# A change to a kernel

A Trainium2 kernel in raw Bass. Each change is traced through the code before it is run; then its result is given, and at the end why.

## The inputs

From the reference program:

~~~python
D_MODEL = 1024
BATCH = 1
SEQ = 512
DEPTH = 1
DEC_BATCH = 1
DEC_SEQ = 32
PAST_LEN = 256
CHUNK = 64
N_META = 16
D_CONV = D_MODEL
CONV_K = 31
N_HEADS = 16
HEAD_DIM = D_MODEL // N_HEADS
D_ATTN = N_HEADS * HEAD_DIM
D_FF = 4 * D_MODEL
Q_BLOCK = 128
EPS = 1e-6
ATTN_SCALE = HEAD_DIM ** -0.5
OFF_Q = 2 * D_CONV
OFF_K = OFF_Q + D_ATTN
OFF_V = OFF_K + D_ATTN
OFF_G = OFF_V + D_ATTN
D_IN = OFF_G + 2 * D_MODEL
kernel_name = "stickbreak_conformer_hybrid_step"
_drawn_inputs = setup_inputs
def setup_inputs(seed: int = 0) -> dict:
    key = jax.random.key(seed)
    ks = jax.random.split(key, 20)
    nrm = jax.random.normal
    f32 = jnp.float32
    return {
        "x_prompt": nrm(ks[0], (BATCH, SEQ, D_MODEL), f32),
        "x_sample": nrm(ks[1], (DEC_BATCH, DEC_SEQ, D_MODEL), f32),
        "cache_k": nrm(ks[2], (DEPTH, DEC_BATCH, PAST_LEN, N_HEADS, HEAD_DIM), f32),
        "cache_v": nrm(ks[3], (DEPTH, DEC_BATCH, PAST_LEN, N_HEADS, HEAD_DIM), f32),
        "cache_conv": 0.5 * nrm(ks[4], (DEPTH, DEC_BATCH, CONV_K - 1, D_CONV), f32),
        "meta": nrm(ks[5], (N_META, D_MODEL), f32),
        "g_mix": 1.0 + 0.1 * nrm(ks[6], (DEPTH, D_MODEL), f32),
        "w_in": nrm(ks[7], (DEPTH, D_MODEL, D_IN), f32) * D_MODEL ** -0.5,
        "w_dw": nrm(ks[8], (DEPTH, CONV_K, D_CONV), f32) * CONV_K ** -0.5,
        "b_dw": 0.02 * nrm(ks[9], (DEPTH, D_CONV), f32),
        "g_ln_conv": 1.0 + 0.1 * nrm(ks[10], (DEPTH, D_CONV), f32),
        "b_ln_conv": 0.02 * nrm(ks[11], (DEPTH, D_CONV), f32),
        "w_pw2": nrm(ks[12], (DEPTH, D_CONV, D_MODEL), f32) * D_CONV ** -0.5,
        "w_out": nrm(ks[13], (DEPTH, D_MODEL, D_MODEL), f32) * D_MODEL ** -0.5,
        "g_mlp": 1.0 + 0.1 * nrm(ks[14], (DEPTH, D_MODEL), f32),
        "w_up": nrm(ks[15], (DEPTH, D_MODEL, D_FF), f32) * D_MODEL ** -0.5,
        "w_down": nrm(ks[16], (DEPTH, D_FF, D_MODEL), f32) * D_FF ** -0.5,
        "g_final": 1.0 + 0.1 * nrm(ks[17], (D_MODEL,), f32),
    }
def setup_inputs(seed=0):
    import zlib
    import numpy as np
    out = dict(_drawn_inputs(seed))
    spreads = {}
    factors = {'b_dw': 4.637, 'b_ln_conv': 8.0}
    for name, (base, spread) in spreads.items():
        noise = np.random.default_rng([zlib.crc32(name.encode()), seed]).standard_normal(out[name].shape)
        drawn = base * np.exp(spread * noise) if base else spread * noise
        out[name] = __import__('jax').numpy.asarray(drawn.astype(out[name].dtype))
    for name, factor in factors.items():
        out[name] = (out[name] * factor).astype(out[name].dtype)
    return out
~~~

## The kernel

This version passes the check below. Parts that the changes do not touch are left out, as marked.

~~~python
from contextlib import ExitStack
import concourse.bass as bass
from concourse import mybir
P = 128
ACT = mybir.ActivationFunctionType
ALU = mybir.AluOpType
F32 = mybir.dt.float32
F32R = mybir.dt.float32r
BF16 = mybir.dt.bfloat16
D = 1024
KC = D // P
HEADS, HD = 16, 64
META, SEQ, DEC = 16, 512, 32
PAST = 256
TAPS = 31
PAD = TAPS - 1
FF = 4 * D
EPS = 1e-6
TOK = META + SEQ + DEC
OUTTOK = SEQ + DEC
HALF, HALFO = TOK // 2, OUTTOK // 2
KEYS = 5 * P
NEG = -1e30
LOOP_UNITS = 6
N_LOOP = KC * LOOP_UNITS
RING_LOOP, RING = 3, 4
GROUPS_PER_STAGE = KC // 4
ROUNDS = 4
N_GROUPS = (3 + 2 * ROUNDS) * GROUPS_PER_STAGE
T_Q, T_K, T_KC, T_V, T_VT, T_A, T_B, T_G = range(8)
LOOP_TILES = 8
X_TILES = 5
X_EMPTIED = (3, 2)
FIRST_POST = X_TILES + KC * LOOP_TILES + 1
WARM_UP = 16
KT = [(0, 0, 512, 0), (1, 0, 400, 112), (2, 0, 272, 240), (2, 304, 144, 368)]
LAST, N_LAST = (1, 400), META + DEC
S_CACHE0, S_CACHE1, S_OWN = (2, 272), (2, 448), (1, 416)
BANKS = (0, 2, 1)
BANK_COLS = (512, 448, 480)
S_PV = 448
def build(nc, x_prompt, x_sample, cache_k, cache_v, cache_conv, meta, g_mix, w_in, w_dw, b_dw,
# ... lines 43 to 46 left out
    def weight(w, name):
        return w.rearrange("(k p) (n c) -> p k n c", p=P, c=P)
# ... lines 49 to 55 left out
    def rows(o):
        return o[0, 0].rearrange("t h d -> t (h d)").rearrange("t (n c) -> t n c", c=P)
# ... lines 58 to 60 left out
    with ExitStack() as ctx:
        def sb(name, shape, dt=F32, where=ctx):
            return where.enter_context(nc.sbuf_tensor(name, shape, dt))
        def sem(name):
            return ctx.enter_context(nc.semaphore(name))
# ... lines 66 to 76 left out
        own_all = sb("own_all", [P, P], F32R)
        own_own = sb("own_own", [P, P], F32R)
        cache_meta = sb("cache_meta", [P, P], F32R)
        neg_diag = sb("neg_diag", [P, P], BF16)
        neg_last = sb("neg_last", [P, N_LAST], BF16)
        cw = sb("cw", [P, KC, PAD + TAPS])
        vecs = sb("vecs", [P, 6 * KC])
        eps_col = sb("eps_col", [P, 1])
        rstd_tok = sb("rstd_tok", [P, 5])
        rstd = sb("rstd", [P, TOK])
        keys = ExitStack()
        k_hi = sb("k_hi", [P, TOK], F32R, where=keys)
        k_lo = sb("k_lo", [P, TOK], F32R, where=keys)
        keys.close()
        n32 = sb("n32", [P, 2, TOK])
        sq = n32[:].rearrange("p a c -> p (a c)")[:, 0:D]
        S1, S2, CC = slice(0, 400), slice(400, 672), slice(672, 704)
        SUMS = 704
        def ring_end(buf):
            return buf[:, RING_LOOP].rearrange("p k c -> p (k c)")[:, 0:SUMS]
        sums, sums_hi, sums_lo = ring_end(w_raw), ring_end(w_hi), ring_end(w_lo)
        def vec(n, k):
            return vecs[:, n * KC + k:n * KC + k + 1]
        G_MIX, B_DW, G_LN, B_LN, G_MLP, G_FINAL = range(6)
        late = ExitStack()
# ... lines 102 to 107 left out
        sum_y = sb("sum_y", [P, OUTTOK], where=mid)
        loop = ExitStack()
        vT = sb("vT", [P, KEYS], where=loop)
        ck_tok = sb("ck_tok", [P, 2, P], where=loop)
        start = ExitStack()
        x_tok = sb("x_tok", [P, 5, D], where=start)
        cw_rows = sb("cw_rows", [PAD + TAPS, D], where=start)
        vec_rows = sb("vec_rows", [6 * KC, P], where=start)
        mat_f = sb("mat_f", [P, 5, P], where=start)
        diag = sb("diag", [P, 5, P], where=start)
        start.close()
        qT = sb("qT", [P, OUTTOK], where=loop)
        ckT = sb("ckT", [P, 2 * P], where=loop)
        a_sb = sb("a_sb", [P, TOK], where=loop)
        gate_b = sb("gate_b", [P, TOK], where=loop)
        sp = sb("sp", [P, 3, 512], where=loop)
        ez = sb("ez", [P, 3, 512], where=loop)
        sp_hi = sb("sp_hi", [P, 3, 512], F32R, where=loop)
        sp_lo = sb("sp_lo", [P, 3, 512], F32R, where=loop)
        heads2 = (sp, ez)
        kT = sb("kT", [P, KEYS], where=loop)
# ... lines 129 to 131 left out
        cv_tok = sb("cv_tok", [P, 2, P], where=loop)
        CTX_CACHE = PAD + META + SEQ
        CTX_S = CTX_CACHE + PAD
        CONV_COLS = CTX_S + DEC - META - PAD
        conv_in = sb("conv_in", [P, CTX_S + DEC], where=loop)
        acc = sb("acc", [P, 2, CONV_COLS], where=loop)
        cw_cur = sb("cw_cur", [P, PAD + TAPS], where=loop)
        bdw_cur = sb("bdw_cur", [P, 1], where=loop)
        gate_a = sb("gate_a", [P, OUTTOK], where=loop)
        q_hi = sb("q_hi", [P, OUTTOK], F32R, where=loop)
        q_lo = sb("q_lo", [P, OUTTOK], F32R, where=loop)
        loop.close()
        post = ExitStack()
        gate_c = sb("gate_c", [P, KC, OUTTOK], where=post)
        part = sb("part", [P, 2, OUTTOK], where=post)
        sum_sq = sb("sum_sq", [P, OUTTOK], where=post)
        rows_back = ExitStack()
        y_tok = sb("y_tok", [P, 5, D], where=rows_back)
        rows_back.close()
        s_hi = sb("s_hi", [P, KC, OUTTOK], F32R, where=post)
        s_lo = sb("s_lo", [P, KC, OUTTOK], F32R, where=post)
        post.close()
        mid.close()
        dense = ctx.enter_context(nc.psum_tensor("dense", [P, 2, 2, 512], F32))
        z = ctx.enter_context(nc.psum_tensor("z", [P, 3, 512], F32))
        pv = ctx.enter_context(nc.psum_tensor("pv", [P, 512], F32))
# ... lines 158 to 163 left out
        tile_done = sem("tile_done")
        emptied = [sem("emptied0"), sem("emptied1")]
        consts, mats = sem("consts"), sem("mats")
        rows_turned, rows_kept = sem("rows_turned"), sem("rows_kept")
        sq_done, root_done, diag_done, spread = (sem(n) for n in ("sq_done", "root_done", "diag_done", "spread"))
        sums_step, sums_done, sumshi_done = sem("sums_step"), sem("sums_done"), sem("sumshi_done")
        eps_set, mean_kept = sem("eps_set"), sem("mean_kept")
        ln_step, rstd_done = sem("ln_step"), sem("rstd_done")
        n32_done, nhi_done, r_ready = sem("n32_done"), sem("nhi_done"), sem("r_ready")
        cur_done = sem("cur_done")
        r_ready_pool, qhi_done, khi_done = sem("r_ready_pool"), sem("qhi_done"), sem("khi_done")
        a_kept, gb_abs, gb_exp, gb_ln, gb_log, gb_done = (sem(n) for n in ("a_kept", "gb_abs", "gb_exp", "gb_ln", "gb_log", "gb_done"))
        ga_abs, ga_exp, ga_ln, ga_log, ga_done = (sem(n) for n in ("ga_abs", "ga_exp", "ga_ln", "ga_log", "ga_done"))
        glu_done, tap_done, y_done = sem("glu_done"), sem("tap_done"), sem("y_done")
        q_kept, ckT_kept, k_kept, v_kept = sem("q_kept"), sem("ckT_kept"), sem("k_kept"), sem("v_kept")
        vtok_kept, ktok_kept, glutok_kept = sem("vtok_kept"), sem("ktok_kept"), sem("glutok_kept")
        z_scored, abs_done, exp_done, log_done = sem("z_scored"), sem("abs_done"), sem("exp_done"), sem("log_done")
        sp_done, sphi_done, splo_done = sem("sp_done"), sem("sphi_done"), sem("splo_done")
        cum_done, prob_done, pv_done = sem("cum_done"), sem("prob_done"), sem("pv_done")
        mix_s_done, mix_done, gates_done = sem("mix_s_done"), sem("mix_done"), sem("gates_done")
        kv_out = sem("kv_out")
# ... lines 185 to 193 left out
        POOL_LOWS = (3, 6)
        def lows_before(k):
            by_pool = sum(c < k for c in POOL_LOWS)
            return k - by_pool, by_pool
        def tile(i, t):
            return X_TILES + LOOP_TILES * i + t
        UNIT_TILE = (T_Q, T_K, T_V, T_A, T_B, T_G)
        def emptied_at(g, n):
            return X_EMPTIED[n % 2] + 2 * g + n // 2 + 1
        def psum2(slot, half):
            return dense[:, slot, :, 0:half]
        def cols2(ap, half):
            return ap.rearrange("p (h c) -> p h c", c=half)
        block = ctx.enter_context(nc.Block())
        @block.sync
        def _(sync):
# ... lines 210 to 219 left out
            BASE = [2 * KC, 3 * KC, 4 * KC, 0, KC, 6 * KC]
            def loads(i, first):
                for u in range(LOOP_UNITS):
                    if not (first and u < RING_LOOP):
# ... lines 224 to 241 left out
            def load_group(g, view):
                for n in range(4):
                    sync.wait_ge(lo_done, N_LOOP + 4 * g + n - 3)
                    sync.dma_start(w_raw[:, n], view(n)).then_inc(raw_post[n], 16)
# ... lines 246 to 263 left out
        def _(pool):
# ... lines 265 to 274 left out
            def select(ap, pattern, base, mult, fill, op=ALU.is_ge):
                nonlocal done
                pool.wait_ge(consts, done)
                pool.affine_select(out=ap, in_=ap, pattern=pattern, compare_op=op, fill=fill, base=base, channel_multiplier=mult).then_inc(consts, 1)
                done += 1
# ... lines 280 to 299 left out
            def low(u, s):
                pool.wait_ge(hi_done, u + 1)
                pool.tensor_tensor(w_lo[:, s], w_raw[:, s], w_hi[:, s].bitcast(F32), ALU.subtract).then_inc(lo_done, 1)
            low(0, 0)
            low(1, 1)
            for k in POOL_LOWS:
                pool.wait_ge(nhi_done, k + 1)
                pool.tensor_tensor(r_lo[:, k, :], n32[:, k % 2, :], r_hi[:, k, :].bitcast(F32), ALU.subtract).then_inc(r_ready_pool, 1)
            low(2, 2)
            with pool.Fori(1, N_LOOP // RING_LOOP) as j:
# ... lines 310 to 315 left out
        def _(pe):
            def claim(slot, n):
                pe.wait_ge(emptied[slot], n)
            def passes(wslot, slot, m_hi, m_lo, c0, half, k):
                for n, (w, m) in enumerate(((w_hi, m_hi), (w_hi, m_lo), (w_lo, m_hi))):
                    for h in range(2):
                        mm = nc.tensor.matmul(dense[:, slot, h, 0:half], w[:, wslot, k, :], m[:, k, c0 + h * half:c0 + (h + 1) * half],
                                              start=(k == 0 and n == 0), stop=(k == KC - 1 and n == 2))
                return mm
            def dense_unit(wslot, slot, m_hi, m_lo, c0, half, chunk_ready=None):
                for k in range(KC):
                    if chunk_ready is not None:
                        pe.wait_ge(chunk_ready[0], chunk_ready[1] + k)
                    mm = passes(wslot, slot, m_hi, m_lo, c0, half, k)
                mm.then_inc(tile_done, 1)
            pe.wait_ge(consts, 2)
            for _ in range(WARM_UP):
                nc.tensor.matmul(z[:, 0, 0:P], ones[:], ones[:], start=True, stop=True)
            pe.wait_ge(consts, 6)
            for t in range(X_TILES):
# ... lines 336 to 339 left out
                for k in range(KC):
                    mm = nc.tensor.transpose(dense[:, t % 2, k // 4, (k % 4) * P:(k % 4) * P + n], x_tok[0:n, t, k * P:(k + 1) * P], ident[0:n, 0:n])
                mm.then_inc(tile_done, 1)
            pe.wait_ge(rows_loaded, 16 * 8)
            for k in range(KC):
                nc.tensor.transpose(z[:, 0, k * 61:(k + 1) * 61], cw_rows[:, k * P:(k + 1) * P], ident[0:61, 0:61])
            nc.tensor.transpose(z[:, 1, 0:6 * KC], vec_rows[:], ident[0:6 * KC, 0:6 * KC]).then_inc(rows_turned, 1)
            for t in range(X_TILES):
                n = P if t < 4 else META + DEC
                pe.wait_ge(diag_done, t + 1)
                dst = z[:, 2, t * P:(t + 1) * P] if t < 4 else pv[:, 0:n]
                mm = nc.tensor.matmul(dst, ones[0:n, :], diag[0:n, t, 0:n], start=(t in (0, 4)), stop=True, skip_group_check=True)
            mm.then_inc(spread, 1)
            pe.wait_ge(rows_kept, 2)
            for _ in range(WARM_UP):
                nc.tensor.matmul(z[:, 0, 0:P], ones[:], ones[:], start=True, stop=True)
            pe.wait_ge(mats, 6)
            def scores(i, hh, first=False):
                r = slice(hh * HD, (hh + 1) * HD)
                if hh == 0:
                    pe.wait_ge(ckT_kept, i + 1)
                    pe.wait_ge(q_kept, i + 1)
                    pe.wait_ge(k_kept, i + 1)
                def score(bank, off, keys, q0, q1, start=False):
                    return nc.tensor.matmul(z[:, bank, off:off + q1 - q0], keys, qT[r, q0:q1], start=start, stop=False, skip_group_check=True)
                def score_split(bank, off, j, q0, start=False):
                    for n, (kp, qp) in enumerate(((k_hi, q_hi), (k_hi, q_lo), (k_lo, q_hi))):
                        nc.tensor.matmul(z[:, bank, off:off + SEQ - q0], kp[r, j * P:(j + 1) * P], qp[r, q0:SEQ], start=(start and n == 0), stop=False, skip_group_check=True)
                def mask(bank, off, m):
                    return nc.tensor.matmul(z[:, bank, off:off + m.shape[1]], ident_b[:], m, start=False, stop=False, skip_group_check=True)
                score(*S_CACHE0, ckT[r, 0:P], SEQ, OUTTOK, start=True)
                score(*S_CACHE1, ckT[r, P:2 * P], SEQ, OUTTOK)
                score_split(0, 0, 0, 0, start=True)
                mask(0, 0, neg_diag[:, META:P]).then_inc(z_scored, 1)
                for j in (2, 3):
                    bank, off, _, q0 = KT[j]
                    score_split(bank, off, j, q0)
                    mm = mask(bank, off, neg_diag[:])
                mm.then_inc(z_scored, 1)
                if hh == 0 and not first:
                    pe.wait_ge(mix_s_done, i)
                bank, off, _, q0 = KT[1]
                score_split(bank, off, 1, q0, start=True)
                mask(bank, off, neg_diag[:])
                score(*LAST, kT[r, 4 * P:5 * P], SEQ - META, OUTTOK)
                mask(*LAST, neg_last[:]).then_inc(z_scored, 1)
            def cumulate(head):
                pe.wait_ge(splo_done, 4 * head + 4)
                def add(m, dst, n, parts, src):
                    for part_ in parts:
                        mm = nc.tensor.matmul(z[:, dst[0], dst[1]:dst[1] + n], m[:], part_[src], start=False, stop=False, skip_group_check=True)
                    return mm
                def own(m, dst, n, src):
                    return add(m, dst, n, (sp_hi, sp_lo), (slice(None), src[0], slice(src[1], src[1] + n)))
                def summed(m, dst, n, src):
                    return add(m, dst, n, (sums_hi, sums_lo), (slice(None), src))
                n1, n2, n3 = (KT[j][2] for j in (1, 2, 3))
                own(tri, (0, 0), SEQ, (0, 0))
                own(tri, (2, 0), BANK_COLS[2], (2, 0))
                own(tri, (1, 0), n1, (1, 0))
                own(own_own, LAST, N_LAST, LAST)
                own(negones, (2, n2 - n3), n3 + DEC, KT[3][0:2])
                for cache in (S_CACHE0, S_CACHE1):
                    own(own_all, (2, cache[1] - META), N_LAST, LAST)
                summed(negones, (0, SEQ - n1), n1, S1)
                summed(negones, (1, n1 - n2), n2, S2)
                summed(cache_meta, S_OWN, DEC, CC).then_inc(cum_done, 1)
            def values(i, first=False):
                both = [(slice(hh * HD, (hh + 1) * HD), heads2[hh]) for hh in range(2)]
                pe.wait_ge(vtok_kept, i + 1)
# ... lines 410 to 418 left out
                for n, ((bank, off), v) in enumerate(((S_CACHE0, cv_tok[:, 0]), (S_CACHE1, cv_tok[:, 1]), (S_OWN, v_tok[:, 4]))):
                    for r, prob in both:
                        mm = nc.tensor.matmul(z[r, 1, S_PV:S_PV + DEC], v[:, r], prob[:, bank, off:off + DEC], start=(n == 0), stop=(n == 2), skip_group_check=True)
                mm.then_inc(pv_done, 1)
            def turn_back(src, slot):
                for t in range(5):
                    mm = nc.tensor.transpose(dense[:, slot, t // 4, (t % 4) * P:(t % 4 + 1) * P], src[:, t * P:(t + 1) * P], ident[:])
                return mm
            def keys_back(i, slot):
                pe.wait_ge(glu_done, i + 1)
                turn_back(kT, slot)
                return nc.tensor.transpose(dense[0:92, slot, 1, P:2 * P], conv_in[:, CTX_CACHE - PAD:CTX_S + DEC], ident[:])
            def cache_keys(i):
                pe.wait_ge(ck_loaded, 16 * (i + 1))
                for t in range(2):
                    mm = nc.tensor.transpose(dense[:, 0, 1, (2 + t) * P:(3 + t) * P], ck_tok[:, t, :], ident[:])
                return mm
            def turn(i, prev=None):
                first = prev is None
                def unit(u, slot, out_only=False):
                    pe.wait_ge(lo_done, LOOP_UNITS * i + u + 1)
                    dense_unit(u % RING_LOOP, slot, r_hi, r_lo, META if out_only else 0, HALFO if out_only else HALF)
# ... lines 441 to 489 left out
            def unit(g, n, m_hi, m_lo, ready=None):
                pe.wait_ge(lo_done, N_LOOP + 4 * g + n + 1)
                claim(n % 2, X_EMPTIED[n % 2] + 2 * g + n // 2)
                dense_unit(n, n % 2, m_hi, m_lo, 0, HALFO, ready)
            def group(g, m_hi, m_lo, ready=None):
                for n in range(4):
                    unit(g, n, m_hi, m_lo, ready)
            def gate_conv(f):
                pe.wait_ge(lo_done, N_LOOP + f + 1)
                if f >= 3:
                    claim(f % 2, X_EMPTIED[f % 2] + f // 2)
                dense_unit(f % RING, f % 2, r_hi, r_lo, META, HALFO)
# ... lines 502 to 537 left out
            def tokens_back(f):
                pe.wait_ge(xg_done, f + 1)
                if f == 4:
                    pe.wait_ge(half_kept, 4)
                for t in range(4):
                    dst = pv if t == 3 else z[:, t]
                    mm = nc.tensor.transpose(dst[:, (f % 4) * P:(f % 4 + 1) * P], xT[:, f, META + t * P:META + (t + 1) * P], ident[:])
                mm.then_inc(turned, 1)
            def sample_back(f):
                pe.wait_ge(xg_done, f + 1)
                return nc.tensor.transpose(dense[0:DEC, 0, f // 4, (f % 4) * P:(f % 4 + 1) * P], xT[:, f, META + SEQ:], ident[:])
# ... lines 549 to 573 left out
        def _(act):
            def high(s, raw_sem, raw_count, free_tile):
                act.wait_ge(raw_sem, raw_count)
                if free_tile is not None:
                    act.wait_ge(tile_done, free_tile)
                nc.scalar.activation(w_hi[:, s], w_raw[:, s], ACT.Copy).then_inc(hi_done, 1)
# ... lines 580 to 588 left out
            LAST_TOK = META + DEC
# ... lines 590 to 601 left out
            def inverse_root(psum_sem, count, step, cols, half):
                act.wait_ge(psum_sem, count)
                nc.scalar.activation(cols2(rstd[:, 0:cols], half), z[:, 0:2, 0:half], ACT.Ln, scale=1.0 / D, bias=eps_col[:, 0:1]).then_inc(ln_step, 1)
                act.wait_ge(ln_step, step)
                nc.scalar.activation(rstd[:, 0:cols], rstd[:, 0:cols], ACT.Exp, scale=-0.5).then_inc(rstd_done, 1)
            def split_high(n, cols, ready, ready_count, dst, done):
                act.wait_ge(ready, ready_count)
                nc.scalar.activation(dst, n32[:, n % 2, 0:cols], ACT.Copy).then_inc(done, 1)
# ... lines 610 to 612 left out
            def log_sigmoid_parts(src, dst, half, tile_n, s_abs, s_exp, s_ln, count):
                act.wait_ge(tile_done, tile_n)
                nc.scalar.activation(cols2(dst, half), src, ACT.Abs).then_inc(s_abs, 1)
                act.wait_ge(s_abs, count)
                nc.scalar.activation(dst, dst, ACT.Exp, scale=-1.0).then_inc(s_exp, 1)
                act.wait_ge(s_exp, count)
                nc.scalar.activation(dst, dst, ACT.Ln, bias=1.0).then_inc(s_ln, 1)
            def softplus_logs(head, hh, between=None):
                ez = heads2[hh]
                def a(n):
                    b, c = BANKS[n], BANK_COLS[BANKS[n]]
                    act.wait_ge(z_scored, 3 * head + n + 1)
                    nc.scalar.activation(ez[:, b, 0:c], z[:, b, 0:c], ACT.Abs).then_inc(abs_done, 1)
                def e(n):
                    b, c = BANKS[n], BANK_COLS[BANKS[n]]
                    act.wait_ge(abs_done, 3 * head + n + 1)
                    nc.scalar.activation(ez[:, b, 0:c], ez[:, b, 0:c], ACT.Exp, scale=-1.0).then_inc(exp_done, 1)
                def l(n):
                    b, c = BANKS[n], BANK_COLS[BANKS[n]]
                    act.wait_ge(exp_done, 3 * head + n + 1)
                    nc.scalar.activation(ez[:, b, 0:c], ez[:, b, 0:c], ACT.Ln, bias=1.0).then_inc(log_done, 1)
                def h(n):
                    b, c = BANKS[n], BANK_COLS[BANKS[n]]
                    act.wait_ge(sp_done, 3 * head + n + 1)
                    nc.scalar.activation(sp_hi[:, b, 0:c], ez[:, b, 0:c], ACT.Copy).then_inc(sphi_done, 1)
                def hs(_):
                    act.wait_ge(sums_done, head + 1)
                    nc.scalar.activation(sums_hi, sums, ACT.Copy).then_inc(sumshi_done, 1)
                for step, n in ((a, 0), (a, 1), (e, 0), (a, 2), (e, 1), (l, 0), (e, 2), (l, 1), (l, 2), (h, 0), (h, 1), (h, 2), (hs, 0)):
                    if step is h and n == 0 and between is not None:
                        between()
                    step(n)
            def probabilities(head, hh):
                prob = heads2[hh]
                act.wait_ge(cum_done, head + 1)
                for b in BANKS:
                    c = BANK_COLS[b]
                    nc.scalar.activation(prob[:, b, 0:c], z[:, b, 0:c], ACT.Exp).then_inc(prob_done, 1)
            def rows_out(buf, prompt, sample, i):
                n = bass.ds(i, 1)
                act.dma_start(prompt[0:4 * P, n, :].rearrange("(t p) n c -> p t (n c)", p=P), buf[:, 0:4, :]).then_inc(kv_out, 16)
                act.dma_start(prompt[4 * P:4 * P + META, n, :].rearrange("t n c -> t (n c)"), buf[0:META, 4, :]).then_inc(kv_out, 16)
                act.dma_start(sample[:, n, :].rearrange("t n c -> t (n c)"), buf[META:META + DEC, 4, :]).then_inc(kv_out, 16)
            def unturn(tile_n, dst, slot):
                act.wait_ge(tile_done, tile_n)
                nc.scalar.activation(dst[:, 0:4, :].rearrange("p t c -> p (t c)"), dense[:, slot, 0, :], ACT.Copy)
                return nc.scalar.activation(dst[:, 4, :], dense[:, slot, 1, 0:P], ACT.Copy)
            def attn_gate(i):
                log_sigmoid_parts(psum2(1, HALFO), gate_a[:], HALFO, tile(i, T_G) + 1, ga_abs, ga_exp, ga_ln, i + 1)
            def attn_gate_end(i):
                act.wait_ge(ga_log, i + 1)
                nc.scalar.activation(gate_a[:], gate_a[:], ACT.Exp).then_inc(ga_done, 1)
            def keys_out(i, tile_n, slot):
                act.wait_ge(kv_out, 16 * (8 * i + 3))
                unturn(tile_n, k_tok, slot)
                nc.scalar.activation(glu_tok[:], dense[0:92, slot, 1, P:2 * P], ACT.Copy).then_inc(ktok_kept, 1)
                act.wait_ge(ktok_kept, i + 1)
                rows_out(k_tok, nkp, nks, i)
                act.dma_start(ncp[:, bass.ds(i, 1), :].rearrange("t n c -> t (n c)"), glu_tok[0:PAD, :]).then_inc(kv_out, 16)
                act.dma_start(ncs[:, bass.ds(i, 1), :].rearrange("t n c -> t (n c)"), glu_tok[92 - PAD:92, :]).then_inc(kv_out, 16)
            def turn(i, prev=None):
                first = prev is None
                def high_ahead(u):
                    free = tile(i, UNIT_TILE[u - RING_LOOP]) + 1
                    high(u % RING_LOOP, raw_loop[u % LOOP_UNITS], 16 * (i + 1 + u // LOOP_UNITS), free)
                act.wait_ge(tile_done, tile(i, T_Q) + 1)
                nc.scalar.activation(cols2(q_hi[:], HALFO), psum2(0, HALFO), ACT.Copy, scale=HD ** -0.5)
                nc.scalar.activation(cols2(qT[:], HALFO), psum2(0, HALFO), ACT.Copy, scale=HD ** -0.5).then_inc(qhi_done, 1)
                if not first:
                    high_ahead(3)
                act.wait_ge(tile_done, tile(i, T_K) + 1)
                nc.scalar.activation(cols2(k_hi[:], HALF), psum2(1, HALF), ACT.Copy).then_inc(khi_done, 1)
                if first:
                    high_ahead(3)
                high_ahead(4)
                act.wait_ge(tile_done, tile(i, T_KC) + 1)
                nc.scalar.activation(ckT[:], dense[:, 0, 1, 2 * P:4 * P], ACT.Copy).then_inc(ckT_kept, 1)
                if not first:
                    keys_out(prev, tile(i, T_KC) + 1, 0)
                    probabilities(2 * i - 1, 1)
                high_ahead(5)
                def values_out():
                    if not first:
                        act.wait_ge(kv_out, 16 * 8 * i)
                    unturn(tile(i, T_VT) + 1, v_tok, 0).then_inc(vtok_kept, 1)
                    act.wait_ge(vtok_kept, i + 1)
                    rows_out(v_tok, nvp, nvs, i)
                softplus_logs(2 * i, 0, values_out)
                act.wait_ge(tile_done, tile(i, T_A) + 1)
                nc.scalar.activation(cols2(a_sb[:], HALF), psum2(1, HALF), ACT.Copy).then_inc(a_kept, 1)
                high_ahead(6)
                log_sigmoid_parts(psum2(0, HALF), gate_b[:], HALF, tile(i, T_B) + 1, gb_abs, gb_exp, gb_ln, i + 1)
# ... lines 705 to 715 left out
            def high_post(g, n):
                high((n + 2) % RING, raw_post[(n + 2) % RING], 16 * g if n == 0 else 16 * (g + 1), FIRST_POST + 4 * g + n - 1)
            def post_group(g, body, last=False):
                for n in range(4):
                    if not (last and n >= 2):
                        high_post(g, n)
                    body(n)
            def gate_conv(f, func, tile_n=None):
                act.wait_ge(tile_done, tile_n or FIRST_POST + f + 1)
                nc.scalar.activation(cols2(gate_c[:, f, :], HALFO), psum2(f % 2, HALFO), func).then_inc(emptied[f % 2], 1)
            def squares(ks):
                for k in ks:
                    act.wait_ge(centred, k + 1)
                    if k >= 2:
                        act.wait_ge(ssum_done, k - 1)
                    nc.scalar.activation(part[:, k % 2, :], yconv[:, k, :], ACT.Square).then_inc(ysq_done, 1)
            def silu(ks):
                for k in ks:
                    act.wait_ge(u_done, k + 1)
                    nc.scalar.activation(n32[:, k % 2, 0:OUTTOK], yconv[:, k, :], ACT.Silu, bias=vec(B_LN, k)).then_inc(silu_done, 1)
                    act.wait_ge(silu_done, k + 1)
                    nc.scalar.activation(s_hi[:, k, :], n32[:, k % 2, 0:OUTTOK], ACT.Copy).then_inc(nhi_done, 1)
            gate_conv(0, ACT.Copy, FIRST_POST)
            keys_out(KC - 1, FIRST_POST + 2, 0)
# ... lines 740 to 766 left out
            def post(first, last, body):
                with act.Fori(first, last) as g:
                    post_group(g, lambda n: body(g, 4 * (g - first) + n, n))
            def merge(g, f, n):
                act.wait_ge(m_done, f + 1)
                nc.scalar.activation(r_hi[:, bass.ds(f, 1), 0:OUTTOK].rearrange("p n c -> p (n c)"), n32[:, n % 2, 0:OUTTOK], ACT.Copy).then_inc(mhi_done, 1)
            post(2, 4, merge)
            act.preload_act_table_set("natural_log_exp_and_others")
            def out_squares(g, f, n):
                fs = bass.ds(f, 1)
                x_cur = xT[:, fs, META:].rearrange("p n c -> p (n c)")
                act.wait_ge(emptied[n % 2], emptied_at(g, n))
                nc.scalar.activation(s_hi[:, fs, :].rearrange("p n c -> p (n c)"), x_cur, ACT.Copy, scale=vecs[:, bass.ds(G_MLP * KC + f, 1)]).then_inc(uhi_done, 1)
                nc.scalar.activation(n32[:, 0, 0:OUTTOK], x_cur, ACT.Square).then_inc(x2sq_done, 1)
                act.wait_ge(x2sum_done, f + 1)
            post(4, 6, out_squares)
            def up(g, f, n, half):
                U = 2 * KC * ((g0 - 6) // 8) + f
                act.wait_ge(emptied[n % 2], emptied_at(g, n))
                nc.scalar.activation(n32[:, n % 2, 0:OUTTOK], n32[:, n % 2, 0:OUTTOK], ACT.Square).then_inc(u32_done, 1)
                act.wait_ge(u32_done, U + 1)
                hi = (r_hi, u_hi)[half]
                nc.scalar.activation(hi[:, bass.ds(f - KC * half, 1), 0:OUTTOK].rearrange("p n c -> p (n c)"), n32[:, n % 2, 0:OUTTOK], ACT.Copy).then_inc(uhi_done, 1)
# ... lines 790 to 807 left out
            def half_back(t):
                act.wait_ge(turned, 4)
                nc.scalar.activation(y_tok[:, t, 0:D // 2], pv[:] if t == 3 else z[:, t], ACT.Copy).then_inc(half_kept, 1)
# ... lines 811 to 835 left out
        def _(dve):
            nc.vector.memset(eps_col[:], EPS).then_inc(eps_set, 1)
            def keep_x(t):
                n = P if t < 4 else META + DEC
                dve.wait_ge(tile_done, t + 1)
                nc.vector.tensor_copy(xT[:, :, t * P:t * P + n], dense[:, t % 2].rearrange("p h (k c) -> p (h k) c", c=P)[:, :, 0:n]).then_inc(emptied[t % 2], 1)
# ... lines 842 to 851 left out
            def normalise():
                for k in range(KC + 1):
                    if k < KC:
                        if k >= 2:
                            if k - 2 in POOL_LOWS:
                                dve.wait_ge(r_ready_pool, lows_before(k - 1)[1])
                            else:
                                dve.wait_ge(r_ready, lows_before(k - 1)[0])
                        nc.vector.scalar_tensor_tensor(n32[:, k % 2, :], xT[:, k, :], vec(G_MIX, k), rstd[:], ALU.mult, ALU.mult).then_inc(n32_done, 1)
                    if k >= 1 and k - 1 not in POOL_LOWS:
                        dve.wait_ge(nhi_done, k)
                        nc.vector.tensor_tensor(r_lo[:, k - 1, :], n32[:, (k - 1) % 2, :], r_hi[:, k - 1, :].bitcast(F32), ALU.subtract).then_inc(r_ready, 1)
# ... lines 864 to 868 left out
            def conv(i, taps):
                for k in taps:
                    src, w, dst = conv_in[:, META + k:META + k + CONV_COLS], cw_cur[:, PAD + k:PAD + k + 1], acc[:, k % 2, :]
                    if k < 2:
                        nc.vector.tensor_scalar(dst, src, w, None, ALU.mult).then_inc(tap_done, 1)
                    else:
                        dve.wait_ge(tap_done, TAPS * i + k - 1)
                        nc.vector.scalar_tensor_tensor(dst, src, w, dst, ALU.mult, ALU.add).then_inc(tap_done, 1)
            def gate_mix(i):
                mixed_cur = mixed[:, bass.ds(i, 1), :].rearrange("p n c -> p (n c)")
                dve.wait_ge(ga_done, i + 1)
                dve.wait_ge(pv_done, i + 1)
                nc.vector.tensor_tensor(mixed_cur[:, SEQ:], z[:, 1, S_PV:S_PV + DEC], gate_a[:, SEQ:], ALU.mult).then_inc(mix_s_done, 1)
                nc.vector.tensor_tensor(mixed_cur[:, 0:SEQ], pv[:], gate_a[:, 0:SEQ], ALU.mult).then_inc(mix_done, 1)
            def attn_gate(i):
                dve.wait_ge(ga_ln, i + 1)
                nc.vector.scalar_tensor_tensor(cols2(gate_a[:], HALFO), psum2(1, HALFO), 0.0, cols2(gate_a[:], HALFO), ALU.min, ALU.subtract).then_inc(ga_log, 1)
            def conv_end(i):
                y_cur = yconv[:, bass.ds(i, 1), :].rearrange("p n c -> p (n c)")
                dve.wait_ge(tap_done, TAPS * (i + 1))
                nc.vector.scalar_tensor_tensor(y_cur[:, 0:SEQ], acc[:, 0, 0:SEQ], bdw_cur[:, 0:1], acc[:, 1, 0:SEQ], ALU.add, ALU.add)
                nc.vector.scalar_tensor_tensor(y_cur[:, SEQ:], acc[:, 0, CONV_COLS - DEC:], bdw_cur[:, 0:1], acc[:, 1, CONV_COLS - DEC:], ALU.add, ALU.add).then_inc(y_done, 1)
                dve.wait_ge(y_done, i + 1)
                nc.vector.tensor_tensor(sum_y[:], sum_y[:], y_cur, ALU.add).then_inc(sumy_done, 1)
            CONV = [range(a, b) for a, b in ((0, 8), (8, 11), (11, 12), (12, 13), (13, 16), (16, 24), (24, 27), (27, 28), (28, 29), (29, TAPS))]
            def turn(i, prev=None):
                first = prev is None
                def conv_before(n):
                    if not first:
                        conv(prev, CONV[n])
                def softplus_sum(head, n, hh):
                    sp = heads2[hh]
                    b, c = BANKS[n], BANK_COLS[BANKS[n]]
                    dve.wait_ge(log_done, 3 * head + n + 1)
                    nc.vector.scalar_tensor_tensor(sp[:, b, 0:c], z[:, b, 0:c], 0.0, sp[:, b, 0:c], ALU.max, ALU.add).then_inc(sp_done, 1)
                def softplus_low(head, n, hh):
                    sp = heads2[hh]
                    b, c = BANKS[n], BANK_COLS[BANKS[n]]
                    dve.wait_ge(sphi_done, 3 * head + n + 1)
                    nc.vector.tensor_tensor(sp_lo[:, b, 0:c], sp[:, b, 0:c], sp_hi[:, b, 0:c].bitcast(F32), ALU.subtract).then_inc(splo_done, 1)
                n1, n2, n3 = (KT[j][2] for j in (1, 2, 3))
                o3 = KT[3][1]
                def tile_sums(head, hh):
                    sp = heads2[hh]
                    dve.wait_ge(sp_done, 3 * head + 3)
                    nc.vector.tensor_copy(sums[:, S2.start:S2.start + n2 - n3], sp[:, 2, 0:n2 - n3])
                    nc.vector.tensor_tensor(sums[:, S2.stop - n3:S2.stop], sp[:, 2, n2 - n3:n2], sp[:, 2, o3:o3 + n3], ALU.add)
                    nc.vector.tensor_tensor(sums[:, CC], sp[:, 2, S_CACHE0[1]:S_CACHE0[1] + DEC], sp[:, 2, S_CACHE1[1]:S_CACHE1[1] + DEC], ALU.add)
                    nc.vector.tensor_copy(sums[:, 0:n1 - n2], sp[:, 1, 0:n1 - n2]).then_inc(sums_step, 1)
                    dve.wait_ge(sums_step, 2 * head + 1)
                    last = sums[:, S2.stop - META:S2.stop]
                    nc.vector.tensor_tensor(last, last, sp[:, 1, LAST[1]:LAST[1] + META], ALU.add).then_inc(sums_step, 1)
                    dve.wait_ge(sums_step, 2 * head + 2)
                    nc.vector.tensor_tensor(sums[:, n1 - n2:n1], sp[:, 1, n1 - n2:n1], sums[:, S2], ALU.add).then_inc(sums_done, 1)
                def sums_low(head):
                    dve.wait_ge(sumshi_done, head + 1)
                    nc.vector.tensor_tensor(sums_lo, sums, sums_hi.bitcast(F32), ALU.subtract).then_inc(splo_done, 1)
                def keep_keys(t, slot, dst, kept):
                    dve.wait_ge(tile_done, tile(i, t) + 1)
                    nc.vector.tensor_copy(cols2(dst[:, 0:TOK], HALF), psum2(slot, HALF))
                    nc.vector.tensor_copy(dst[:, TOK:TOK + META], dense[:, slot, 0, 0:META]).then_inc(kept, 1)
                dve.wait_ge(qhi_done, i + 1)
                nc.vector.scalar_tensor_tensor(cols2(q_lo[:], HALFO), psum2(0, HALFO), HD ** -0.5, cols2(q_hi[:].bitcast(F32), HALFO), ALU.mult, ALU.subtract).then_inc(q_kept, 1)
                conv_before(4)
                dve.wait_ge(khi_done, i + 1)
                nc.vector.tensor_tensor(cols2(k_lo[:], HALF), psum2(1, HALF), cols2(k_hi[:].bitcast(F32), HALF), ALU.subtract)
                dve.wait_ge(tile_done, tile(i, T_KC) + 1)
                nc.vector.tensor_copy(cols2(kT[:, 0:TOK], HALF), psum2(1, HALF))
                nc.vector.tensor_copy(kT[:, TOK:TOK + META], dense[:, 1, 0, 0:META]).then_inc(k_kept, 1)
                conv_before(5)
                keep_keys(T_V, 1, vT, v_kept)
                if not first:
                    gate_mix(prev)
                conv_before(6)
                for n in range(3):
# ... lines 944 to 957 left out
                dve.wait_ge(gb_ln, i + 1)
                nc.vector.scalar_tensor_tensor(cols2(gate_b[:], HALF), psum2(0, HALF), 0.0, cols2(gate_b[:], HALF), ALU.min, ALU.subtract).then_inc(gb_log, 1)
                dve.wait_ge(gb_done, i + 1)
                nc.vector.tensor_tensor(conv_in[:, PAD:CTX_CACHE], a_sb[:, 0:META + SEQ], gate_b[:, 0:META + SEQ], ALU.mult)
                nc.vector.tensor_tensor(conv_in[:, CTX_S:], a_sb[:, META + SEQ:], gate_b[:, META + SEQ:], ALU.mult).then_inc(glu_done, 1)
                dve.wait_ge(glu_done, i + 1)
                dve.wait_ge(cur_done, i + 1)
# ... lines 965 to 981 left out
            gate_mix(KC - 1)
            nc.vector.memset(sum_sq[:], 0.0).then_inc(mean_kept, 1)
            dve.wait_ge(mean_done, 1)
            nc.vector.tensor_scalar(cols2(rstd[:, 0:OUTTOK], HALFO), z[:, 0:2, 0:HALFO], 1.0 / D, None, ALU.mult).then_inc(mean_kept, 1)
# ... lines 986 to 1016 left out
            def residual(tile_n, slot, x_cur):
                dve.wait_ge(tile_done, tile_n)
                nc.vector.tensor_tensor(cols2(x_cur, HALFO), psum2(slot, HALFO), cols2(x_cur, HALFO), ALU.add).then_inc(emptied[slot], 1)
            def add_square(count):
                dve.wait_ge(x2sq_done, count)
                nc.vector.tensor_tensor(n32[:, 1, 0:OUTTOK], n32[:, 1, 0:OUTTOK], n32[:, 0, 0:OUTTOK], ALU.add).then_inc(x2sum_done, 1)
# ... lines 1023 to 1035 left out
            def up(g, g0, n, half):
                f = 4 * (g - g0) + n
                U = 2 * KC * ((g0 - 6) // 8) + f
                tile_n = FIRST_POST + 4 * g + n + 1
                dve.wait_ge(tile_done, tile_n)
                nc.vector.scalar_tensor_tensor(cols2(n32[:, n % 2, 0:OUTTOK], HALFO), psum2(n % 2, HALFO), 0.0, cols2(rstd[:, 0:OUTTOK], HALFO), ALU.max, ALU.mult)\
                    .then_inc(emptied[n % 2], 1)
                dve.wait_ge(uhi_done, KC + U + 1)
                fs = bass.ds(f - KC * half, 1)
                hi, lo = ((r_hi, r_lo), (u_hi, u_lo))[half]
                nc.vector.tensor_tensor(lo[:, fs, 0:OUTTOK].rearrange("p n c -> p (n c)"), n32[:, n % 2, 0:OUTTOK],
                                        hi[:, fs, 0:OUTTOK].rearrange("p n c -> p (n c)").bitcast(F32), ALU.subtract).then_inc(u_ready, 1)
# ... lines 1048 to 1076 left out
_INS = ["x_prompt", "x_sample", "cache_k", "cache_v", "cache_conv", "meta", "g_mix", "w_in", "w_dw", "b_dw",
        "g_ln_conv", "b_ln_conv", "w_pw2", "w_out", "g_mlp", "w_up", "w_down", "g_final"]
_OUTS = [(1, SEQ, D), (1, DEC, D), (1, 1, META + SEQ, HEADS, HD), (1, 1, META + SEQ, HEADS, HD), (1, 1, PAD, D),
         (1, 1, DEC, HEADS, HD), (1, 1, DEC, HEADS, HD), (1, 1, PAD, D)]
def kernel(**inputs):
# ... lines 1082 to 1086 left out
    for name in _INS:
        a = _np.ascontiguousarray(inputs[name])
        arrays[f"in_{name}_dram"] = a
        args.append(nc.dram_tensor(f"in_{name}_dram", a.shape, mybir.dt.from_np(a.dtype), kind="ExternalInput").ap())
    for n, shape in enumerate(_OUTS):
        args.append(nc.dram_tensor(f"out_{n}_dram", shape, F32, kind="ExternalOutput").ap())
# ... lines 1093 to 1096 left out
~~~

## The check

Each version is built for the chip and then run in the instruction-level simulator with its race detector on. The run must end, and the outputs must be finite and agree with the reference within bounds. A version can fail by a data race, a semaphore race, a deadlock, NaN or inf, wrong values, a read of memory that it has not written, or a refusal by the build. The simulator fills memory that was never written with NaN and refuses most reads of bytes that still belong to an earlier tile. The race detector takes semaphore waits and drains, with what follows from them, as order. Queue order serves between TensorE's matmuls and transposes, except in the row-tile case below; on another engine it does not order a compute instruction's write after an earlier compute instruction's read, whatever the distance. It also counts as data races, when nothing orders them, two engines on one PSUM bank and 32-partition quadrant, reads included; two matmuls from different row tiles of one tiling mode into one bank and quadrant; and two Pool instructions in which different Q7 cores both read or both write the same 16 partitions, the cores being counted from each operand's start partition. A wait on an engine's compute instruction covers its earlier compute instructions. Most reads of SBUF or PSUM bytes last written under another tensor's name are refused, padding included.

## Change 1, to the kernel above

~~~diff
--- before.py
+++ after.py
@@ -83,12 +83,14 @@
         vecs = sb("vecs", [P, 6 * KC])
         eps_col = sb("eps_col", [P, 1])
         rstd_tok = sb("rstd_tok", [P, 5])
-        rstd = sb("rstd", [P, TOK])
         keys = ExitStack()
-        k_hi = sb("k_hi", [P, TOK], F32R, where=keys)
-        k_lo = sb("k_lo", [P, TOK], F32R, where=keys)
+        k_both = sb("k_both", [P, 2, TOK], F32R, where=keys)
+        q_low = sb("q_low", [P, 2, OUTTOK], F32R, where=keys)
         keys.close()
         n32 = sb("n32", [P, 2, TOK])
+        rstd = sb("rstd", [P, TOK])
+        sum_sq = sb("sum_sq", [P, OUTTOK])
+        HEAD_ROWS = (slice(0, HD), slice(HD, P))
         sq = n32[:].rearrange("p a c -> p (a c)")[:, 0:D]
         S1, S2, CC = slice(0, 400), slice(400, 672), slice(672, 704)
         SUMS = 704
@@ -116,7 +118,7 @@
         mat_f = sb("mat_f", [P, 5, P], where=start)
         diag = sb("diag", [P, 5, P], where=start)
         start.close()
-        qT = sb("qT", [P, OUTTOK], where=loop)
+        q_end = sb("q_end", [P, 2, META + DEC], where=loop)
         ckT = sb("ckT", [P, 2 * P], where=loop)
         a_sb = sb("a_sb", [P, TOK], where=loop)
         gate_b = sb("gate_b", [P, TOK], where=loop)
@@ -138,13 +140,11 @@
         cw_cur = sb("cw_cur", [P, PAD + TAPS], where=loop)
         bdw_cur = sb("bdw_cur", [P, 1], where=loop)
         gate_a = sb("gate_a", [P, OUTTOK], where=loop)
-        q_hi = sb("q_hi", [P, OUTTOK], F32R, where=loop)
-        q_lo = sb("q_lo", [P, OUTTOK], F32R, where=loop)
+        q_twice = sb("q_twice", [P, 2, OUTTOK], F32R, where=loop)
         loop.close()
         post = ExitStack()
         gate_c = sb("gate_c", [P, KC, OUTTOK], where=post)
         part = sb("part", [P, 2, OUTTOK], where=post)
-        sum_sq = sb("sum_sq", [P, OUTTOK], where=post)
         rows_back = ExitStack()
         y_tok = sb("y_tok", [P, 5, D], where=rows_back)
         rows_back.close()
@@ -172,6 +172,7 @@
         n32_done, nhi_done, r_ready = sem("n32_done"), sem("nhi_done"), sem("r_ready")
         cur_done = sem("cur_done")
         r_ready_pool, qhi_done, khi_done = sem("r_ready_pool"), sem("qhi_done"), sem("khi_done")
+        q_doubled = sem("q_doubled")
         a_kept, gb_abs, gb_exp, gb_ln, gb_log, gb_done = (sem(n) for n in ("a_kept", "gb_abs", "gb_exp", "gb_ln", "gb_log", "gb_done"))
         ga_abs, ga_exp, ga_ln, ga_log, ga_done = (sem(n) for n in ("ga_abs", "ga_exp", "ga_ln", "ga_log", "ga_done"))
         glu_done, tap_done, y_done = sem("glu_done"), sem("tap_done"), sem("y_done")
@@ -355,20 +356,20 @@
                 nc.tensor.matmul(z[:, 0, 0:P], ones[:], ones[:], start=True, stop=True)
             pe.wait_ge(mats, 6)
             def scores(i, hh, first=False):
-                r = slice(hh * HD, (hh + 1) * HD)
                 if hh == 0:
                     pe.wait_ge(ckT_kept, i + 1)
                     pe.wait_ge(q_kept, i + 1)
                     pe.wait_ge(k_kept, i + 1)
+                    pe.wait_ge(q_doubled, i + 1)
                 def score(bank, off, keys, q0, q1, start=False):
-                    return nc.tensor.matmul(z[:, bank, off:off + q1 - q0], keys, qT[r, q0:q1], start=start, stop=False, skip_group_check=True)
+                    return nc.tensor.matmul(z[:, bank, off:off + q1 - q0], keys, q_end[:, hh, q0 - SEQ + META:q1 - SEQ + META], start=start, stop=False, skip_group_check=True)
                 def score_split(bank, off, j, q0, start=False):
-                    for n, (kp, qp) in enumerate(((k_hi, q_hi), (k_hi, q_lo), (k_lo, q_hi))):
-                        nc.tensor.matmul(z[:, bank, off:off + SEQ - q0], kp[r, j * P:(j + 1) * P], qp[r, q0:SEQ], start=(start and n == 0), stop=False, skip_group_check=True)
+                    for n, qp in enumerate((q_twice, q_low)):
+                        nc.tensor.matmul(z[:, bank, off:off + SEQ - q0], k_both[:, hh, j * P:(j + 1) * P], qp[:, hh, q0:SEQ], start=(start and n == 0), stop=False, skip_group_check=True)
                 def mask(bank, off, m):
                     return nc.tensor.matmul(z[:, bank, off:off + m.shape[1]], ident_b[:], m, start=False, stop=False, skip_group_check=True)
-                score(*S_CACHE0, ckT[r, 0:P], SEQ, OUTTOK, start=True)
-                score(*S_CACHE1, ckT[r, P:2 * P], SEQ, OUTTOK)
+                score(*S_CACHE0, ckT[:, 0:P], SEQ, OUTTOK, start=True)
+                score(*S_CACHE1, ckT[:, P:2 * P], SEQ, OUTTOK)
                 score_split(0, 0, 0, 0, start=True)
                 mask(0, 0, neg_diag[:, META:P]).then_inc(z_scored, 1)
                 for j in (2, 3):
@@ -381,7 +382,7 @@
                 bank, off, _, q0 = KT[1]
                 score_split(bank, off, 1, q0, start=True)
                 mask(bank, off, neg_diag[:])
-                score(*LAST, kT[r, 4 * P:5 * P], SEQ - META, OUTTOK)
+                score(*LAST, kT[:, 4 * P:5 * P], SEQ - META, OUTTOK)
                 mask(*LAST, neg_last[:]).then_inc(z_scored, 1)
             def cumulate(head):
                 pe.wait_ge(splo_done, 4 * head + 4)
@@ -676,12 +677,16 @@
                     free = tile(i, UNIT_TILE[u - RING_LOOP]) + 1
                     high(u % RING_LOOP, raw_loop[u % LOOP_UNITS], 16 * (i + 1 + u // LOOP_UNITS), free)
                 act.wait_ge(tile_done, tile(i, T_Q) + 1)
-                nc.scalar.activation(cols2(q_hi[:], HALFO), psum2(0, HALFO), ACT.Copy, scale=HD ** -0.5)
-                nc.scalar.activation(cols2(qT[:], HALFO), psum2(0, HALFO), ACT.Copy, scale=HD ** -0.5).then_inc(qhi_done, 1)
+                for hh, r in enumerate(HEAD_ROWS):
+                    nc.scalar.activation(cols2(q_twice[r, hh, :], HALFO), dense[r, 0, :, 0:HALFO], ACT.Copy, scale=HD ** -0.5).then_inc(qhi_done, 1)
+                for hh, r in enumerate(HEAD_ROWS):
+                    mm = nc.scalar.activation(q_end[r, hh, :], dense[r, 0, 1, HALFO - META - DEC:HALFO], ACT.Copy, scale=HD ** -0.5)
+                mm.then_inc(qhi_done, 1)
                 if not first:
                     high_ahead(3)
                 act.wait_ge(tile_done, tile(i, T_K) + 1)
-                nc.scalar.activation(cols2(k_hi[:], HALF), psum2(1, HALF), ACT.Copy).then_inc(khi_done, 1)
+                for hh, r in enumerate(HEAD_ROWS):
+                    nc.scalar.activation(cols2(k_both[r, hh, :], HALF), dense[r, 1, :, 0:HALF], ACT.Copy).then_inc(khi_done, 1)
                 if first:
                     high_ahead(3)
                 high_ahead(4)
@@ -690,6 +695,10 @@
                 if not first:
                     keys_out(prev, tile(i, T_KC) + 1, 0)
                     probabilities(2 * i - 1, 1)
+                act.wait_ge(qhi_done, 3 * i + 2)
+                for hh, (r, other) in enumerate(zip(HEAD_ROWS, reversed(HEAD_ROWS))):
+                    mm = nc.scalar.activation(q_twice[other, hh, :], q_twice[r, hh, :].bitcast(F32), ACT.Copy)
+                mm.then_inc(q_doubled, 1)
                 high_ahead(5)
                 def values_out():
                     if not first:
@@ -927,11 +936,19 @@
                     dve.wait_ge(tile_done, tile(i, t) + 1)
                     nc.vector.tensor_copy(cols2(dst[:, 0:TOK], HALF), psum2(slot, HALF))
                     nc.vector.tensor_copy(dst[:, TOK:TOK + META], dense[:, slot, 0, 0:META]).then_inc(kept, 1)
-                dve.wait_ge(qhi_done, i + 1)
-                nc.vector.scalar_tensor_tensor(cols2(q_lo[:], HALFO), psum2(0, HALFO), HD ** -0.5, cols2(q_hi[:].bitcast(F32), HALFO), ALU.mult, ALU.subtract).then_inc(q_kept, 1)
+                if first:
+                    dve.wait_ge(tile_done, tile(i, T_Q) + 1)
+                    for hh, other in enumerate(reversed(HEAD_ROWS)):
+                        nc.vector.tensor_copy(q_low[other, hh, :], sum_y[other, :])
+                        nc.vector.memset(q_end[other, hh, :], 0.0)
+                for hh, r in enumerate(HEAD_ROWS):
+                    dve.wait_ge(qhi_done, 3 * i + 2 + hh)
+                    mm = nc.vector.scalar_tensor_tensor(cols2(q_low[r, hh, :], HALFO), dense[r, 0, :, 0:HALFO], HD ** -0.5, cols2(q_twice[r, hh, :].bitcast(F32), HALFO), ALU.mult, ALU.subtract)
+                mm.then_inc(q_kept, 1)
                 conv_before(4)
-                dve.wait_ge(khi_done, i + 1)
-                nc.vector.tensor_tensor(cols2(k_lo[:], HALF), psum2(1, HALF), cols2(k_hi[:].bitcast(F32), HALF), ALU.subtract)
+                dve.wait_ge(khi_done, 2 * i + 2)
+                for hh, (r, other) in enumerate(zip(HEAD_ROWS, reversed(HEAD_ROWS))):
+                    nc.vector.tensor_tensor(cols2(k_both[other, hh, :], HALF), dense[r, 1, :, 0:HALF], cols2(k_both[r, hh, :].bitcast(F32), HALF), ALU.subtract)
                 dve.wait_ge(tile_done, tile(i, T_KC) + 1)
                 nc.vector.tensor_copy(cols2(kT[:, 0:TOK], HALF), psum2(1, HALF))
                 nc.vector.tensor_copy(kT[:, TOK:TOK + META], dense[:, 1, 0, 0:META]).then_inc(k_kept, 1)
~~~

### Trace

1. Hunks in order.
 - Allocation: `k_hi`, `k_lo` become `k_both` [P,2,560] and `q_low` [P,2,544] under `keys`. `rstd` and `sum_sq` now lie over them, after `n32`. `HEAD_ROWS` is 0:64 and 64:128.
 - Loop tensors: `qT` (2176 B) becomes `q_end` (384 B). `q_hi` and `q_lo` become `q_twice`. `sum_sq` leaves `post`.
 - New semaphore `q_doubled`.
 - `scores`: 128-row contractions with `q_end`, `q_twice`, `q_low` and `k_both`, plus a wait on `q_doubled`.
 - ScalarE `turn`: Q and K copies split per head; `qhi_done` rises three per turn, `khi_done` two; a later copy doubles `q_twice` across partition halves.
 - VectorE `turn`: first-turn zero fill, then `q_low` and the low half of `k_both` per head.

2. Does the algebra hold? For head hh, `k_both` holds high keys in r and low keys in the other half, and `q_twice` holds the high query in both, so their product is hi·hi + lo·hi. `q_low` holds the low query in r and zeros elsewhere, giving hi·lo. These are the three old terms. For plain scores, `q_end` is zero on the other head's rows, so full-height `ckT` and `kT` add nothing from that head.

3. Are the `q_end` indices right? HALFO = 272, so `HALFO - META - DEC:HALFO` is 224:272 of the second half, query columns 496 to 543. `score` maps SEQ to 16 and OUTTOK to 48, while SEQ-META maps to 0. Widths are 32 and 48, matching DEC and N_LAST.

4. Do the `keys` overlays fit? `k_both` takes 4480 B and `q_low` 4352 B, 8832 in all. `n32`, `rstd` and `sum_sq` take 4480 + 2240 + 2176 = 8896, so they cover it. `q_low` lies over `rstd` and `sum_sq`. The first `q_low` write follows `dve.wait_ge(tile_done, tile(i, T_Q) + 1)`; that Q tile needs every `r_lo` chunk, each made after `rstd` was read. At the other end, the `sum_sq` memset follows `gate_mix(KC - 1)`, whose `pv_done` wait covers all earlier TensorE scores. The `rstd` write follows `mean_done`.

5. Does the smaller `q_end` push a later tensor under the start buffers? `start` spans 20480 + 4096 + 512 + 2560 + 2560 = 30208 B. The tensors from `q_end` through `sp_lo` take 384 + 1024 + 2240 + 2240 + 4·6144 = 30464 B. `kT` therefore begins past the start region. The tensors inside it are first written after Q, K or score tiles.

6. Do post tensors meet loop tensors differently? From the loop base, `sp` is now 9472 to 15616 and `ez` 15616 to 21760. `gate_c` spans 0 to 17408 and now touches `ez` in chunk 7. A wait on gate tile 7 covers the last `values` reads if TensorE issues those first; that order is left out. Space grows by 2176 − 1792 = 384 B on the loop path, too little to pursue.

7. Who writes the zero halves? `q_end` gets a VectorE memset, and `q_low` a copy of `sum_y`. The `sum_y` clear is left out, so its value at the first turn stays open. `q_kept` is raised after both fills and covers them for TensorE.

8. Are the new operands legal by partition? Each stays within a 64-row half starting at 0 or 64. In the `k_both` low subtraction both inputs start at r and only the output starts at the other half. One input is PSUM, one SBUF, so the Trainium skill's limit of one PSUM tensor input for VectorE holds.

9. Are the ScalarE self-waits right? In turn 0, `q_twice` hh=0 raises `qhi_done` to 1, hh=1 to 2, and the second `q_end` copy to 3. The doubling waits for 3i+2 = 2, both `q_twice` copies. In turn 4 the values are 13, 14, 15 and the wait is 14; in turn 7 they are 22, 23, 24 and the wait is 23. The doubling then raises `q_doubled` to i+1, which `scores` awaits.

10. Are those same counts enough for VectorE? `dve.wait_ge(qhi_done, 3 * i + 2 + hh)` is 3i+2 for hh=0. In turn 0 that is 2, met when the `q_twice` hh=1 copy ends. ScalarE still has both `q_end` copies to do. The first reads `dense[0:64, 0, 1, 224:272]`: slot 0, half 1, one 2 KiB bank, quadrants 0 and 1. The released VectorE instruction reads `dense[0:64, 0, :, 0:272]`, both banks of slot 0 on the same two quadrants. Both engines are then on bank (0,1), quadrants 0 and 1.

11. Does anything else order that pair? The first `q_end` copy carries no increment; only the second does, to 3. VectorE waits for 3 only at hh=1, after issuing the hh=0 instruction. ScalarE waits on nothing of VectorE between the `q_twice` and `q_end` copies. The fills of the first turn delay VectorE but create no order, and later turns lack them. The Trainium skill's PSUM page counts ScalarE reads against VectorE reads on one bank and quadrant as a collision, and says colliding reads mostly return wrong data. The check counts it as a data race.

12. Does hh=1 share the fault? It waits for 3i+3, after both `q_end` copies, so its reads of rows 64 to 127 are clear. While hh=0 runs, the second `q_end` copy reads rows 64 to 127, other quadrants, which is allowed. Only the hh=0 pair is open.

13. Is the K side the same? VectorE waits `khi_done` for 2i+2, which is the second and last ScalarE copy of slot 1, so no ScalarE read of those banks remains. The later `ckT` copy uses slot 0, and TensorE's claim on it is partly left out.

14. Weighing: algebra, indices and printed overlays hold. The unseen `sum_y` clear and gate order are lesser doubts. The unordered pair in steps 10 and 11 is present on every turn, the first included, and depends on no unseen line, since the whole ScalarE and VectorE Q sequences are printed. The forecast is a PSUM bank conflict in turn 0 between the first `q_end` copy and the hh=0 `q_low` subtraction.

Verdict before the run: it fails with a data race (chance of passing: 6 in 100).

### Result

The version failed with a data race.

~~~text
PsumBankConflict: PSUM bank conflict (core 0): DVE READ(dense) and the earlier Activation READ(dense) both use PSUM bank 1, partitions 0-31, and nothing orders them: the earlier instruction is Activation instruction #26 and engine DVE is only synchronized with Activation instructions through #25.
Prior Instruction I-4472 : ACT Activation out=[dt.float32@q_end_set:[[96, 64], [1, 48]]] in=[dt.float32@dense_set+736:[[2048, 64], [1, 48]], 0, 0.125, 0] func=ActivationFunctionType.Copy 
Current Instruction I-5719 : DVE TensorScalarPtr wait:S[qhi_done]>=2 out=[dt.float32r@q_low_set:[[1088, 64], [1, 544]]] in=[dt.float32@dense_set:[[2048, 64], [512, 2], [1, 272]], 0.125, dt.float32@q_twice_set:[[1088, 64], [1, 544]]] op0=AluOpType.mult reverse0=False op1=AluOpType.subtract reverse1=False apply_transpose=False is_tensor_scalar_addr=False is_scalar_tensor_tensor=True is_tensor_tensor_scan=False negate_second_output=False 
~~~

## Trying a fix

Steps 10 and 11 found this: Activation #26 is the first `q_end` copy, reading `dense` bank 1, while the DVE's `qhi_done>=2` covers only #25, the second `q_twice` copy. One wait for the third increment, placed before both subtractions, supplies the missing order.

~~~diff
--- before.py
+++ after.py
@@ -942,6 +942,6 @@
                         nc.vector.tensor_copy(q_low[other, hh, :], sum_y[other, :])
                         nc.vector.memset(q_end[other, hh, :], 0.0)
+                dve.wait_ge(qhi_done, 3 * i + 3)
                 for hh, r in enumerate(HEAD_ROWS):
-                    dve.wait_ge(qhi_done, 3 * i + 2 + hh)
                     mm = nc.vector.scalar_tensor_tensor(cols2(q_low[r, hh, :], HALFO), dense[r, 0, :, 0:HALFO], HD ** -0.5, cols2(q_twice[r, hh, :].bitcast(F32), HALFO), ALU.mult, ALU.subtract)
                 mm.then_inc(q_kept, 1)
~~~

The third `qhi_done` increment sits on the second `q_end` copy, so 3i+3 covers every ScalarE read of the Q tile before either subtraction starts. ScalarE reaches that count without waiting on those subtractions, so no cycle arises, and no space changes. What remains is a hidden second fault: the `sum_y` clear, or `gate_c` chunk 7 reaching into `ez`. Both rest on left-out lines and are likely in order. Chance of passing: 86 in 100.

The patched version passed the check.

The pass confirms the unordered read by the first `q_end` copy as the fault and the third increment as enough; the patched version was not run on a chip. It cures the race. The hh=0 subtraction now also waits for the second `q_end` copy, on other quadrants, so that permitted overlap is given up. An increment on the first `q_end` copy, with the counts renumbered, could keep it. The forecast's two doubts rested on left-out lines; neither showed.

## Why change 1 failed

The deciding rule, in the check and the Trainium skill's PSUM page, is that two engines must be kept by order from touching one bank and quadrant at the same time, reads included. Before the change one increment per turn, on the `qT` copy after the `q_hi` copy, guarded VectorE's read: a wait for it covered both ScalarE reads of the tile. A chip is exposed where the short copy and the subtraction overlap.

The trace in hindsight. Steps 10 and 11 decided it and hold: the count 3i+2 is met with the `q_end` copy of rows 0 to 63 outstanding, and nothing else orders the pair. Step 13 says too much: ScalarE reads slot 1 again later in the turn, in the `a_sb` copy, and `khi_done` at 2i+2 ends only its reads of the K tile. The half-height claim of step 8 holds for the ScalarE and VectorE operands only; the new matmul operands in `scores` span all 128 rows. Steps 6, 7 and part of 13 rested on left-out lines: the gate order, the `sum_y` clear and the slot 0 claim. The patched version leaves the `sum_y` fill and the overlays alone, so its pass settles those doubts for the check, not for the chip.

To carry over. When one PSUM copy is split into several with shared counts, check that the count another engine waits for covers the last copy that touches the same bank and quadrants, unless something else orders the two, and treat an unordered read by another engine as a conflict too.
